# A change to a kernel

A Trainium2 kernel in Tile for eight cores. Each change is traced through the code before it is run; then its result is given, and at the end why.

## The inputs

From the reference program:

~~~python
D_MODEL = 2048
BATCH = 1
SEQ = 256
DEPTH = 1
CONV_DIM = D_MODEL
CONV_WIDTH = 3
GDN_K_HEADS = 16
GDN_V_HEADS = 32
GDN_K_DIM = D_MODEL // GDN_K_HEADS
GDN_V_DIM = D_MODEL // GDN_V_HEADS
GDN_QK_WIDTH = GDN_K_HEADS * GDN_K_DIM
GDN_V_WIDTH = GDN_V_HEADS * GDN_V_DIM
GDN_CONV_WIDTH = 4
GDN_CHUNK = 64
FOX_HEADS = 16
FOX_DIM = D_MODEL // FOX_HEADS
FOX_WIDTH = FOX_HEADS * FOX_DIM
Q_BLOCK = 128
D_FF = 4 * D_MODEL
LN_EPS = 1e-5
NORM_EPS = 1e-6
DEEPNORM_ALPHA = (2 * DEPTH) ** 0.25
DEEPNORM_BETA = (8 * DEPTH) ** -0.25
SPLIT_SIZES = (CONV_DIM, CONV_DIM, CONV_DIM,
               GDN_QK_WIDTH, GDN_QK_WIDTH, GDN_V_WIDTH, GDN_V_WIDTH,
               GDN_V_HEADS, GDN_V_HEADS,
               FOX_WIDTH, FOX_WIDTH, FOX_WIDTH, FOX_HEADS,
               D_MODEL, D_MODEL, D_MODEL)
IN_WIDTH = sum(SPLIT_SIZES)
kernel_name = 'hybrid_conv_gdn_fox_gated_merge_deepnorm_adaln'
~~~

The reference program's inputs, by name, type and shape, before any split over the cores:

~~~text
x: bfloat16 [1, 256, 2048]
c: bfloat16 [1, 2048]
w_ada: bfloat16 [1, 2048, 12288]
b_ada: bfloat16 [1, 12288]
w_in: bfloat16 [1, 2048, 26704]
conv_w: bfloat16 [1, 3, 2048]
gdn_conv_w: bfloat16 [1, 4, 6144]
gdn_a_log: bfloat16 [1, 32]
gdn_dt_bias: bfloat16 [1, 32]
gdn_norm_w: bfloat16 [1, 64]
fox_f_bias: bfloat16 [1, 16]
w_branch_a: bfloat16 [1, 2048, 2048]
w_branch_b: bfloat16 [1, 2048, 2048]
w_branch_c: bfloat16 [1, 2048, 2048]
w_o: bfloat16 [1, 2048, 2048]
ln1_g: bfloat16 [1, 2048]
ln1_b: bfloat16 [1, 2048]
w_ff1: bfloat16 [1, 2048, 8192]
w_ff2: bfloat16 [1, 8192, 2048]
ln2_g: bfloat16 [1, 2048]
ln2_b: bfloat16 [1, 2048]
~~~

## The kernel

This version passes the check below. Parts that the changes do not touch are left out, as marked.

~~~python
import itertools
import numpy as np
import ml_dtypes
from concourse import mybir, bass
BF = mybir.dt.bfloat16
FP = mybir.dt.float32
ACT = mybir.ActivationFunctionType
ALU = mybir.AluOpType
AX = mybir.AxisListType
G8 = [list(range(8))]
ALPHA = 2.0 ** 0.25
LEVELS = [2, 4, 8, 16, 32, 64]
SEC = dict(cb=0, cc=2048, ch=4096, gq=6144, gk=8192, gv=10240, gz=12288, gate=14336,
           fq=14400, fk=16448, fv=18496, ff=20544, ma=20560, mb=22608, mc=24656)
def input_shard_spec():
    s = ("core_a", "core_b", "hbm")
    return {
        "w_branch_a": (None, None, s), "w_branch_b": (None, None, s), "w_branch_c": (None, None, s),
        "w_o": (None, None, s), "w_ff1": (None, None, s), "w_ff2": (None, s, None),
        "conv_w": (None, None, s), "gdn_a_log": (None, s), "gdn_dt_bias": (None, s),
        "fox_f_bias": (None, s), "ln1_g": (None, s), "ln1_b": (None, s),
    }
def _consts():
    i = np.arange(128)
    r, c = i[:, None], i[None, :]
    low1 = ((r // 2 == c // 2) & (r % 2 == 1) & (c % 2 == 0)).astype(np.float32)
    b = [-low1, -low1.T]
    for n in LEVELS:
        m = ((r // (2 * n) == c // (2 * n)) & ((r // n) % 2 == 1) & ((c // n) % 2 == 0)).astype(np.float32)
        b.append(-m.T)
    b.append((r == c // 16) * 1.0)
    cb = np.stack(b, 1).astype(ml_dtypes.bfloat16)
    cf = ((r % 16 == c % 16) / 2048.0).astype(np.float32)
    return cb, cf
def kernel(tc, ins, outs):
    nc = tc.nc
    V, S, P, T = nc.vector, nc.scalar, nc.gpsimd, nc.tensor
    cbn, cfn = _consts()
    cb_d = nc.inline_tensor(cbn, name="cb_d")
    cf_d = nc.inline_tensor(cfn, name="cf_d")
    cs_d = nc.inline_tensor((np.arange(256)[None, :] - 112 == np.arange(128)[:, None] % 16).astype(ml_dtypes.bfloat16), name="cs_d")
    with tc.sbuf_pool(name="w", bufs=10) as wp, tc.sbuf_pool(name="k", bufs=1) as kp, tc.sbuf_pool(name="b", bufs=5) as bp, \
            tc.sbuf_pool(name="t", bufs=2) as tp, tc.psum_pool(name="mm", bufs=4) as mp, \
            tc.psum_pool(name="ms", bufs=3) as sp:
        xfull = bp.tile([128, 4256], BF, name="xfull", tag="big")[:, 0:4096].rearrange("p (n c) -> p n c", n=2)
        XQ = ((0, 4), (4, 8), (8, 12), (12, 16))
        def xload(eng, i):
            k0, k1 = XQ[i]
            eng.dma_start(out=xfull[:, :, k0 * 128:k1 * 128], in_=ins["x"][0, :, k0 * 128:k1 * 128].rearrange("(n p) c -> p n c", p=128))
        xload(S, 0)
        crow = kp.tile([16, 128], BF, name="crow")
        S.dma_start(out=crow[:], in_=ins["c"][0, :].rearrange("(k p) -> k p", p=128))
        cft = kp.tile([128, 5, 128], FP, name="cft")
        TRI = cft[:, 0, :]
        pid = nc.sync.partition_id()
        pida = nc.scalar.partition_id()
        gate = [None]
        def behind(ins):
            if gate[0] is not None:
                tc.add_manual_dep(ins.ins, gate[0].ins.name,
                                  mybir.DependencyInfo(mybir.DependencyClass.Sync, mybir.DependencyReason.DATA), reason="exchange first")
            return ins
        flight = []
        def wdma(out, src, depth=3):
            ins = behind(nc.sync.dma_start(out=out, in_=src))
            if len(flight) >= depth:
                tc.add_manual_dep(ins.ins, flight[-depth].ins.name,
                                  mybir.DependencyInfo(mybir.DependencyClass.Sync, mybir.DependencyReason.DATA), reason="bounded stream")
            flight.append(ins)
        def follow(ins):
            tc.add_manual_dep(ins.ins, flight[-2].ins.name,
                              mybir.DependencyInfo(mybir.DependencyClass.Sync, mybir.DependencyReason.DATA), reason="in the stream's order")
            return ins
        def wslot(src, name, gates=None, pieces=((0, 8), (8, 16)), depth=3):
            t = wp.tile([128, 16, 256], BF, name=name, tag="w")
            sr = src.rearrange("(kt p) c -> p kt c", p=128)
            for i, (k0, k1) in enumerate(pieces):
                if gates is not None:
                    gate[0] = gates[i]
                wdma(t[:, k0:k1, :], sr[:, k0:k1, :], depth)
            return t
        def mm_tile(name):
            return mp.tile([128, 512], FP, name=name, tag="mm")
        def big(name):
            return bp.tile([128, 4256], BF, name=name, tag="big")[:]
        def ms_tile(shape, dt, name):
            return sp.tile(shape, dt, name=name, tag="ms")
        def bc(ap, ax, shape):
            return ap.unsqueeze(ax).broadcast_to(shape)
        nstream = [0]
        def exchange(dst, src, hold=None, **pat):
            nstream[0] += 1
            st = f"x{nstream[0]}"
            if hold is not None:
                tc.hold_ready_signals(G8, hold, stream=st)
            with tc.collective(replica_groups=G8, shared_outs=[dst], sems=1, stream=st) as cc:
                inc = cc.remote_dma_broadcast_einops(dst, src, remote_sem=cc.sems[0], **pat)
                trig = cc.last_trigger.ins
                cc.wait_inc(cc.sems[0], inc, acquire=[dst])
            return trig
        def gather(dst, src, pat, hold=None, **kw):
            return exchange(dst, src, hold, repeat=pat, **kw)
        def alltoall(dst, src, pat, hold=None, **kw):
            return exchange(dst, src, hold, rearrange=pat, **kw)
        S.preload_act_table_set("natural_log_exp_and_others")
        w_ada = ins["w_ada"]
        def ada_src(s):
            return w_ada[0, :, bass.ds(pid * 256 + s * 2048, 256)]
        ada_t = [wp.tile([128, 16, 256], BF, name=f"ada{s}", tag="w") for s in range(2)]
        AQ = ((0, 6), (6, 11), (11, 14), (14, 16))
        for k0, k1 in AQ:
            for s in range(2):
                nc.sync.dma_start(out=ada_t[s][:, k0:k1, :], in_=ada_src(s)[k0 * 128:k1 * 128, :].rearrange("(kt p) c -> p kt c", p=128))
        w_in = ins["w_in"]
        for i in (1, 2, 3):
            xload(nc.sync, i)
        def sec_slot(nm, **kw):
            return wslot(w_in[0, :, bass.ds(pid * 256 + SEC[nm], 256)], "w_" + nm, **kw)
        wgt = kp.tile([128, 1536], BF, name="wgt", tag="MF")
        wgl = wgt[:, 0:160].rearrange("p (t c) -> p t c", t=2)
        vec = kp.tile([23, 256], BF, name="vec")
        gcst = kp.tile([128, 10], BF, name="gcst")
        normw = kp.tile([128, 64], BF, name="normw")
        S.dma_start(out=vec[0:6, :], in_=ins["b_ada"][0, :].rearrange("(s c) -> s c", s=6)[:, bass.ds(pida * 256, 256)])
        ones_b = kp.tile([128, 128], BF, name="ones_b")
        V.memset(ones_b[:], 1.0)
        onesf = kp.tile([128, 128], FP, name="onesf")
        V.memset(onesf[:], 1.0)
        ONESF = onesf[:]
        c128_b = kp.tile([128, 128], BF, name="c128_b")
        V.memset(c128_b[:], 128.0)
        kb = kp.tile([128, 4], FP, name="kb")
        for i, val in enumerate((1.0, 1e-6, 128e-6, 1e-5)):
            V.memset(kb[:, i:i + 1], val)
        epsr = kp.tile([128, 2], FP, name="epsr")
# ... lines 136 to 138 left out
        idt = kp.tile([128, 128], BF, name="idt")
        P.affine_select(out=idt[:], in_=ones_b[:], compare_op=ALU.is_equal, fill=0.0, base=0, pattern=[[-1, 128]], channel_multiplier=1)
        ident = idt[:]
        pidp = nc.gpsimd.partition_id()
        P.dma_start(out=vec[6:9, :], in_=ins["conv_w"][0, :, :])
        for s in range(3):
            P.dma_start(out=vec[9 + 4 * s:13 + 4 * s, :], in_=ins["gdn_conv_w"][0, :, bass.ds(pidp * 256 + s * 2048, 256)])
        for i, nm in enumerate(["ln1_g", "ln1_b"]):
            P.dma_start(out=vec[21 + i:22 + i, :], in_=ins[nm][:, :])
        wj = sp.tile([128, 512], FP, name="wj", tag="fx", bufs=1)
        def warm(n, src):
            for _ in range(n):
                T.matmul(wj[:, 0:src.free_size()], lhsT=ones_b[:], rhs=src, start=True, stop=True)
        def sigmoid(dst, src, p=128):
            S.activation(dst, src, ACT.Exp, scale=-1.0)
            S.activation(dst, dst, ACT.Ln, bias=ONE[0:p])
            S.activation(dst, dst, ACT.Exp, scale=-1.0)
        def rsqrt(dst, src, eps, scale=1.0):
            S.activation(dst, src, ACT.Ln, bias=eps, scale=scale)
            S.activation(dst, dst, ACT.Exp, scale=-0.5)
        cth = kp.tile([16, 128], FP, name="cth")
        sigmoid(cth[:], crow[:], 16)
        cact = kp.tile([16, 128], BF, name="cact")
        V.tensor_tensor(cact[:], cth[:], crow[:], op=ALU.mult)
        ps = ms_tile([128, 16], BF, "ct_ps")
        T.transpose(ps[:], cact[:], ident[0:16, 0:16])
        cT = kp.tile([128, 16], BF, name="cT")
        V.tensor_copy(cT[:], ps[:])
        cTf = kp.tile([128, 16], FP, name="cTf")
        V.tensor_copy(cTf[:], cT[:])
        xT = big("xT")[:, 0:4096].rearrange("p (k c) -> p k c", k=16)
        def xtrans(i):
            for k in range(XQ[i][0], XQ[i][1], 2):
                ps = (mm_tile if k % 4 else lambda nm: ms_tile([128, 512], FP, nm))("xt_ps")[:].bitcast(BF)[:, 0:512].rearrange("p (k c) -> p k c", k=2)
                for e in range(2):
                    for n in range(2):
                        T.transpose(ps[:, e, n * 128:(n + 1) * 128], xfull[:, n, (k + e) * 128:(k + e + 1) * 128], ident)
                (V.tensor_copy if k <= 4 else S.copy)(xT[:, k:k + 2, :], ps[:])
        vT = kp.tile([128, 2, 23], FP, name="vT")
        def col(t, i):
            return vT[:, t, i:i + 1]
        mloc = kp.tile([128, 4], FP, name="mloc")
        addc = kp.tile([1, 4], BF, name="addc")
        V.memset(addc[:], 0.0)
        V.memset(addc[:, 1:2], 1.0)
        V.memset(addc[:, 3:4], 1.0)
        aps = mm_tile("ada_ps")
        with tc.manual_schedule(engines={mybir.EngineType.PE}):
            T.matmul(aps[:, 0:4], lhsT=ones_b[0:1, :], rhs=addc[:], start=True, stop=False)
            xtrans(0)
# ... lines 189 to 210 left out
        mall = kp.tile([128, 8, 4], FP, name="mall")
        utr = gather(mall[:], mloc[:], "R p x -> S p R x")
        for kt in range(16):
            V.tensor_scalar(uT[:, kt, :], xT[:, kt, :], mall[:, kt // 2, 2 * (kt % 2) + 1:2 * (kt % 2) + 2], mall[:, kt // 2, 2 * (kt % 2):2 * (kt % 2) + 1],
                            op0=ALU.mult, op1=ALU.add)
        for c0, c1, nm in ((0, 4, "gdn_dt_bias"), (4, 6, "fox_f_bias"), (6, 10, "gdn_a_log")):
            behind(P.dma_start(out=gcst[:, c0:c1], in_=ins[nm][0, :].partition_broadcast(128)))
        xloc = kp.tile([128, 2, 256], FP, name="xloc")
        P.tensor_scalar(xloc[:], xT[:, bass.ds(pidp * 2, 2), :], ALPHA, None, op0=ALU.mult)
        yga = big("yga")[:, 0:4096].rearrange("p (R t c) -> p R t c", R=8, t=2)
        zgw = big("zgw").rearrange("p (k x) -> p k x", k=16)
        ygc, ygb = (big(nm)[:, 0:4096].rearrange("p (R t c) -> p R t c", R=8, t=2) for nm in ("ygc", "ygb"))
        KTS = list(range(16))
        def uk(kt):
            return uT[:, kt, :]
        cbt = kp.tile([128, 3 + len(LEVELS), 128], BF, name="cbt")
        tb2 = kp.tile([128, 2, 128], BF, name="tb2")
        def chan_mm(slot, t, rhs, name, n=256):
            ps = mm_tile(name)
            for kt in KTS:
                T.matmul(ps[:, 0:n], lhsT=slot[:, kt, t * 128:(t + 1) * 128], rhs=rhs(kt), start=kt == KTS[0], stop=kt == KTS[-1])
            return ps
        urhs = uk
        def gk_mm():
            pss = [mm_tile("gk") for _ in range(2)]
            for kt in KTS:
                for t in range(2):
                    T.matmul(pss[t][:, 0:256], lhsT=gk_slot[:, kt, t * 128:(t + 1) * 128], rhs=uk(kt), start=kt == 0, stop=kt == 15)
            return pss
        def conv_silu(nm, row0, dst):
            pss = gk_mm() if nm == "gk" else None
            slot = None if nm == "gk" else sec_slot(nm, pieces=((0, 4), (4, 8), (8, 16)) if nm == "gq" else ((0, 8), (8, 16)), depth=4 if nm == "gq" else 3)
            if nm == "gq":
                pss = [mm_tile("gq") for _ in range(2)]
                for k0 in (0, 8):
                    for t in range(2):
                        for kt in range(k0, k0 + 8):
                            T.matmul(pss[t][:, 0:256], lhsT=slot[:, kt, t * 128:(t + 1) * 128], rhs=uk(kt), start=kt == 0, stop=kt == 15)
            for t in range(2):
                ps = pss[t] if pss else chan_mm(slot, t, urhs, nm)
                acc = tp.tile([128, 256], FP, name="cacc", tag="cacc")
                S.activation(acc[:], ps[:, 0:256], ACT.Copy, scale=col(t, row0 + 3))
# ... lines 253 to 255 left out
                th = tp.tile([128, 256], FP, name="cth2", tag="cth2")
                sigmoid(th[:], acc[:])
                V.tensor_tensor(dst[:, t, :], th[:], acc[:], op=ALU.mult)
        k2 = kp.tile([128, 2, 256], BF, name="k2")
        q2 = kp.tile([128, 2, 256], BF, name="q2")
        v2 = kp.tile([128, 2, 256], BF, name="v2")
        kn = kp.tile([128, 2, 256], BF, name="kn")
        qn = kp.tile([128, 2, 256], BF, name="qn")
        def l2norm(src, dst, lw_, eps):
            sq = tp.tile([128, 2, 256], BF, name="sq", tag="sq")
            V.tensor_tensor(sq[:], src[:], src[:], op=ALU.mult)
            ps = ms_tile([128, 2, 256], FP, "l2_ps")
            T.matmul(ps[:], lhsT=lw_[:], rhs=sq[:], start=True, stop=True)
            rs = tp.tile([128, 2, 256], FP, name="rs", tag="t1", bufs=3)
            rsqrt(rs[:], ps[:], eps)
            V.tensor_tensor(dst[:], src[:], rs[:], op=ALU.mult)
        conv_silu("gk", 13, k2)
        conv_silu("gq", 9, q2)
        for c0, c1, src0 in ((0, 64, 14336), (64, 80, 20544)):
            behind(nc.sync.dma_start(out=wgl[:, :, c0:c1], in_=w_in[0, bass.ds(pid * 256, 256), src0:src0 + c1 - c0].rearrange("(t p) c -> p t c", p=128)))
        wgs = wgt[:, 160:320].rearrange("p (S t c) -> p S t c", S=8, t=2)
        for c0, n, l0 in ((0, 4, 0), (4, 4, 32), (8, 2, 64)):
            for t in range(2):
                wcp = P.tensor_copy(wgs[:, :, t, c0:c0 + n], wgl[:, t, l0:l0 + 8 * n].rearrange("p (S c) -> p S c", S=8))
                tc.add_manual_dep(wcp.ins, utr.name,
                                  mybir.DependencyInfo(mybir.DependencyClass.Sync, mybir.DependencyReason.DATA), reason="u first")
        wg = wgt[:, 320:480].rearrange("p (R x) -> p R x", R=8)
        alltoall(wg, wgs.rearrange("p S t c -> p S (t c)"), "R p S x -> S p R x", hold=utr)
        P.tensor_copy(zgw[:, :, 256:266], wg.rearrange("p R (t c) -> p (R t) c", t=2))
        l2norm(k2, kn, ones_b, E6)
        conv_silu("gv", 17, v2)
        l2norm(q2, qn, c128_b, E6Q)
        zsrc = w_in[0, :, bass.ds(pid * 256 + SEC["gz"], 256)].rearrange("(kt p) c -> p kt c", p=128)
        for k0 in (0, 8):
            wdma(zgw[:, k0:k0 + 8, 0:256], zsrc[:, k0:k0 + 8, :])
        zero = kp.tile([128, 128], FP, name="zero", tag="X0")
        P.memset(zero[:], 0.0)
        for i, (src, op, fill, pc, cm) in enumerate(((onesf, ALU.is_ge, 0.0, 1, -1), (zero, ALU.is_gt, 1e30, -1, 1),
                                                     (zero, ALU.is_ge, -1e30, 1, -1), (zero, ALU.is_ge, -1e30, -1, 1))):
            P.affine_select(out=cft[:, i, :], in_=src[:], compare_op=op, fill=fill, base=0, pattern=[[pc, 128]], channel_multiplier=cm)
        P.affine_select(out=tb2[:, 0, :], in_=ones_b[:], compare_op=ALU.is_ge, fill=0.0, base=0, pattern=[[1, 128]], channel_multiplier=-1)
        P.memset(tb2[:, 1, :], 1.0)
        follow(nc.sync.dma_start(out=cbt[:], in_=cb_d[:, :, :]))
        behind(S.dma_start(out=normw[:], in_=ins["gdn_norm_w"][0, :].partition_broadcast(128)))
        zs = kp.tile([128, 2, 4, 64], FP, name="zs")
        gs = kp.tile([128, 2, 10], FP, name="gs")
        for n in range(2):
            ps = ms_tile([128, 512], FP, "z_ps") if n else sp.tile([128, 512], FP, name="z_ps", tag="fx", bufs=1)
            for kt in KTS:
                T.matmul(ps[:, 0:266], lhsT=uk(kt)[:, n * 128:(n + 1) * 128], rhs=zgw[:, kt, :], start=kt == KTS[0], stop=kt == KTS[-1])
            V.tensor_copy(gs[:, n, :], ps[:, 256:266])
            th = tp.tile([128, 256], FP, name="zth", tag="cth2")
            sigmoid(th[:], ps[:, 0:256])
            zz = tp.tile([128, 256], FP, name="zz", tag="cacc")
            V.tensor_tensor(zz[:], th[:], ps[:, 0:256], op=ALU.mult)
            V.tensor_tensor(zs[:, n], zz[:].rearrange("p (h v) -> p h v", h=4),
                            bc(normw[:], 1, [128, 4, 64]), op=ALU.mult)
        beta = kp.tile([128, 2, 4], FP, name="beta")
        sigmoid(beta[:], gs[:, :, 0:4])
        sx = kp.tile([128, 2, 6], FP, name="sx")
        V.tensor_tensor(sx[:], gs[:, :, 4:10], bc(gcst[:, 0:6], 1, [128, 2, 6]), op=ALU.add)
        V.tensor_scalar(sx[:, :, 4:6], sx[:, :, 4:6], -1.0, None, op0=ALU.mult)
        ab = kp.tile([128, 2, 6], FP, name="ab")
        S.activation(ab[:], sx[:], ACT.Abs)
        ey = kp.tile([128, 2, 6], FP, name="ey")
        S.activation(ey[:], ab[:], ACT.Exp, scale=-1.0)
        wv = kp.tile([128, 2, 6], FP, name="wv")
        V.tensor_scalar(wv[:], ey[:], 1.0, None, op0=ALU.add)
        dv = kp.tile([128, 2, 6], FP, name="dv")
        V.tensor_scalar(dv[:], wv[:], -1.0, None, op0=ALU.add)
        e0 = kp.tile([128, 2, 6], FP, name="e0")
        V.tensor_scalar(e0[:], dv[:], 0.0, None, op0=ALU.is_equal)
        V.tensor_tensor(dv[:], dv[:], e0[:], op=ALU.add)
        V.reciprocal(dv[:], dv[:])
        V.tensor_tensor(dv[:], ey[:], dv[:], op=ALU.mult)
        lw = kp.tile([128, 2, 6], FP, name="lw")
        S.activation(lw[:], wv[:], ACT.Ln)
        V.tensor_tensor(lw[:], lw[:], e0[:], op=ALU.add)
        V.tensor_tensor(lw[:], lw[:], dv[:], op=ALU.mult)
        spl = kp.tile([128, 2, 6], FP, name="spl")
        V.scalar_tensor_tensor(spl[:], sx[:], 0.0, lw[:], op0=ALU.max, op1=ALU.add)
        ea = kp.tile([128, 4], FP, name="ea")
        S.activation(ea[:], gcst[:, 6:10], ACT.Exp)
        V.scalar_tensor_tensor(spl[:, :, 0:4], spl[:, :, 0:4], -1.0, bc(ea[:], 1, [128, 2, 4]), op0=ALU.mult, op1=ALU.mult)
        ghl = kp.tile([128, 2, 2, 6], BF, name="ghl")
        V.tensor_copy(ghl[:, 0], spl[:])
        V.tensor_tensor(ghl[:, 1], spl[:], ghl[:, 0], op=ALU.subtract)
        g = kp.tile([128, 2, 4], FP, name="g")
        V.tensor_copy(g[:], spl[:, :, 0:4])
        ps = ms_tile([128, 2, 8], FP, "gc_ps")
        T.matmul(ps[:, 0, :], lhsT=TRI, rhs=g[:], start=True, stop=True)
        T.matmul(ps[:, 1, :], lhsT=ONESF, rhs=g[:], start=True, stop=True)
        gcum = kp.tile([128, 2, 4], FP, name="gcum")
        V.tensor_copy(gcum[:], ps[:, 0, :].rearrange("p (n h) -> p n h", n=2))
        ngcum = kp.tile([128, 2, 4], FP, name="ngcum")
        V.tensor_scalar(ngcum[:], gcum[:], -1.0, None, op0=ALU.mult)
        ksd = kp.tile([128, 4], FP, name="ksd")
        V.tensor_tensor(ksd[:], ps[:, 1, 0:4], gcum[:, 0, :], op=ALU.subtract)
        S.activation(ksd[:], ksd[:], ACT.Exp)
        bge = kp.tile([128, 4], FP, name="bge")
        S.activation(bge[:], gcum[:, 1, :], ACT.Exp)
        V.tensor_tensor(bge[:], bge[:], beta[:, 1, :], op=ALU.mult)
        D = kp.tile([128, 2, 4, 128], BF, name="D")
        DT = kp.tile([128, 2, 4, 128], BF, name="DT")
        egb = kp.tile([128, 4, 128], BF, name="egb")
        for n in range(2):
            ps = ms_tile([128, 4, 128], FP, "gb_ps")
            with tc.manual_schedule(engines={mybir.EngineType.PE}):
                for h in range(4):
                    for x in range(2):
                        T.matmul(ps[:, h, :], lhsT=ghl[:, x, n, h:h + 1].broadcast_to([128, 128]), rhs=tb2[:, 0, :], start=x == 0, stop=x == 1)
            t1 = tp.tile([128, 4, 128], FP, name="t1", tag="t1", bufs=3)
            V.tensor_tensor(t1[:], ps[:], bc(cft[:, 1, :], 1, [128, 4, 128]), op=ALU.add)
            t2 = tp.tile([128, 4, 128], FP, name="t2", tag="t1", bufs=3)
            V.tensor_tensor(t2[:], ps[:], bc(cft[:, 2, :], 1, [128, 4, 128]), op=ALU.add)
            if n == 1:
                S.activation(egb[:], ps[:], ACT.Exp)
# ... lines 373 to 375 left out
        ktok = kp.tile([128, 2, 2, 128], BF, name="ktok")
        ps = ms_tile([128, 2, 2, 128], BF, "kt_ps")
# ... lines 378 to 381 left out
        ps = ms_tile([128, 2, 4, 64], BF, "vt2_ps")
# ... lines 383 to 385 left out
        Rv = kp.tile([128, 2, 4, 64], BF, name="Rv")
        V.tensor_tensor(Rv[:], ps[:], bc(beta[:], 3, [128, 2, 4, 64]), op=ALU.mult)
        Rw = kp.tile([128, 4, 128], BF, name="Rw")
        KS = kp.tile([128, 4, 128], BF, name="KS")
# ... lines 390 to 392 left out
        qdT = kp.tile([128, 2, 2, 128], BF, name="qdT")
        V.tensor_tensor(qdT[:], bc(qn[:, :, 128:256], 2, [128, 2, 2, 128]), egb[:].rearrange("p (j i) c -> p j i c", j=2), op=ALU.mult)
        INT = kp.tile([128, 2, 4, 128], BF, name="INT")
        Ys = []
        NL = {}
        X, Y = {}, {}
        for n in range(2):
            nsl = slice(n * 128, (n + 1) * 128)
            ps = ms_tile([128, 4, 128], FP, "kk_ps")
            for j in range(2):
                T.matmul(ps[:, j, :], lhsT=kn[:, j, nsl], rhs=kn[:, j, nsl], start=True, stop=True)
            for j in range(2):
                T.matmul(ps[:, 2 + j, :], lhsT=kn[:, j, nsl], rhs=qn[:, j, nsl], start=True, stop=True)
            L = kp.tile([128, 4, 128], BF, name=f"L{n}")
            for h in range(4):
                V.scalar_tensor_tensor(L[:, h, :], ps[:, h // 2, :], beta[:, n, h:h + 1], D[:, n, h, :], op0=ALU.mult, op1=ALU.mult)
            V.tensor_tensor(INT[:, n, :, :].rearrange("p (j i) c -> p j i c", j=2),
                            bc(ps[:, 2:4, :], 2, [128, 2, 2, 128]),
                            DT[:, n, :, :].rearrange("p (j i) c -> p j i c", j=2), op=ALU.mult)
            pt = ms_tile([128, 4, 128], BF, "lt_ps")
            for h in range(4):
                T.transpose(pt[:, h, :], L[:, h, :], ident)
            LT = kp.tile([128, 4, 128], BF, name=f"LT{n}")
            S.copy(LT[:], pt[:])
            X[n] = kp.tile([128, 4, 128], BF, name=f"X{n}")
            Y[n] = kp.tile([128, 4, 128], BF, name=f"Y{n}")
            V.tensor_tensor(X[n][:], L[:], bc(cbt[:, 0, :], 1, [128, 4, 128]), op=ALU.mult)
            V.tensor_tensor(X[n][:], X[n][:], bc(ident, 1, [128, 4, 128]), op=ALU.add)
            V.tensor_tensor(Y[n][:], LT[:], bc(cbt[:, 1, :], 1, [128, 4, 128]), op=ALU.mult)
            V.tensor_tensor(Y[n][:], Y[n][:], bc(ident, 1, [128, 4, 128]), op=ALU.add)
            for li in range(len(LEVELS)):
                NL[n, li] = kp.tile([128, 4, 128], BF, name=f"NL{n}_{li % 2}", tag=f"NL{n}_{li % 2}")
                P.tensor_tensor(NL[n, li][:], LT[:], bc(cbt[:, 2 + li, :], 1, [128, 4, 128]), op=ALU.mult)
        fq = kp.tile([128, 2, 256], BF, name="fq", tag="k2")
        fk = kp.tile([128, 2, 256], BF, name="fk", tag="q2")
        fv = kp.tile([128, 2, 256], BF, name="fv", tag="v2")
        slot = sec_slot("fq")
        for t in range(2):
            ps = chan_mm(slot, t, urhs, "fq_ps")
            S.activation(fq[:, t, :], ps[:, 0:256], ACT.Copy, scale=128.0 ** -0.5)
        slot = sec_slot("fk")
        for t in range(2):
            ps = chan_mm(slot, t, urhs, "fk_ps")
            S.copy(fk[:, t, :], ps[:, 0:256])
        slot = sec_slot("fv")
        for n in range(2):
            ps = mm_tile("fv_ps")
            for kt in KTS:
                T.matmul(ps[:, 0:256], lhsT=uk(kt)[:, n * 128:(n + 1) * 128], rhs=slot[:, kt, :], start=kt == KTS[0], stop=kt == KTS[-1])
            S.copy(fv[:, n, :], ps[:, 0:256])
        MF = kp.tile([128, 2, 384], FP, name="MF", tag="MF")
        for j in range(2):
            ps = sp.tile([128, 256], FP, name="fb_ps", tag="fx", bufs=1)
            for b, terms in enumerate((((0, 0),), ((0, 1), (1, 0)))):
                for n, m in terms:
                    for x in range(2):
                        T.matmul(ps[:, b * 128:(b + 1) * 128], lhsT=ghl[:, x, n, 4 + j:5 + j].broadcast_to([128, 128]), rhs=tb2[:, m, :],
                                 start=n == 0 and x == 0, stop=n == b and x == 1)
            V.tensor_tensor(MF[:, j, 0:128], ps[:, 0:128], cft[:, 3, :], op=ALU.add)
            S.copy(MF[:, j, 128:256], ps[:, 0:128])
            V.tensor_tensor(MF[:, j, 256:384], ps[:, 128:256], cft[:, 3, :], op=ALU.add)
        ycT = kp.tile([128, 2, 256], BF, name="ycT")
        for j in range(2):
            ps = sp.tile([128, 384], FP, name="s_ps", tag="fx", bufs=1)
            T.matmul(ps[:, 0:128], lhsT=fq[:, j, 0:128], rhs=fk[:, j, 0:128], start=True, stop=True)
            T.matmul(ps[:, 128:384], lhsT=fq[:, j, 128:256], rhs=fk[:, j, :], start=True, stop=True)
            s_ = tp.tile([128, 512], FP, name="s_", tag="t1", bufs=3)[:, 0:384]
            V.tensor_tensor(s_[:], ps[:], MF[:, j, :], op=ALU.add)
            mx = tp.tile([128, 2], FP, name="mx", tag="mx")
            V.tensor_reduce(mx[:, 0:1], s_[:, 0:128], axis=AX.X, op=ALU.max)
            V.tensor_reduce(mx[:, 1:2], s_[:, 128:384], axis=AX.X, op=ALU.max)
            V.tensor_scalar(mx[:], mx[:], -1.0, None, op0=ALU.mult)
            pe = tp.tile([128, 384], BF, name="pe", tag="pe")
            sm = tp.tile([128, 2], FP, name="sm", tag="sm")
            S.activation(pe[:, 0:128], s_[:, 0:128], ACT.Exp, bias=mx[:, 0:1], accum_out=sm[:, 0:1])
            S.activation(pe[:, 128:384], s_[:, 128:384], ACT.Exp, bias=mx[:, 1:2], accum_out=sm[:, 1:2])
            V.reciprocal(sm[:], sm[:])
            V.tensor_scalar(pe[:, 0:128], pe[:, 0:128], sm[:, 0:1], None, op0=ALU.mult)
            V.tensor_scalar(pe[:, 128:384], pe[:, 128:384], sm[:, 1:2], None, op0=ALU.mult)
            pt = sp.tile([128, 384], BF, name="pt_ps", tag="fx", bufs=1)
            for i in range(3):
                T.transpose(pt[:, i * 128:(i + 1) * 128], pe[:, i * 128:(i + 1) * 128], ident)
            pT = tp.tile([128, 512], BF, name="pT", tag="pT")
# ... lines 476 to 478 left out
            ps = sp.tile([128, 256], FP, name="fo_ps", tag="fx", bufs=1)
# ... lines 480 to 483 left out
        for li, b in enumerate(LEVELS):
            last = li == len(LEVELS) - 1
            def half(ap, e):
                return ap.rearrange("p h (k e b) -> p h k e b", e=2, b=b)[:, :, :, e, :]
            def packed(ps):
                return ps[:].rearrange("p h (k b) -> p h k b", b=b)
            for n in range(2):
                A = tp.tile([128, 4, 128], BF, name=f"A{n}", tag=f"A{n}")
# ... lines 492 to 495 left out
                S.copy(half(A[:], 0), packed(pa))
                if not last:
                    px = ms_tile([128, 4, 64], FP, "x_ps")
                    for h in range(4):
# ... lines 500 to 505 left out
        o = kp.tile([128, 2, 4, 64], FP, name="o")
        ps = ms_tile([128, 4, 64], FP, "u0_ps")
        for h in range(4):
            T.matmul(ps[:, h, :], lhsT=Y[0][:, h, :], rhs=Rv[:, 0, h, :], start=True, stop=True)
        u0 = kp.tile([128, 4, 64], BF, name="u0")
        V.tensor_copy(u0[:], ps[:])
        ps = ms_tile([128, 4, 64], FP, "u1_ps")
        for h in range(4):
            T.matmul(ps[:, h, :], lhsT=Y[1][:, h, :], rhs=Rv[:, 1, h, :], start=True, stop=True)
        u1 = kp.tile([128, 4, 64], FP, name="u1")
        S.copy(u1[:], ps[:])
        ps = ms_tile([128, 4, 128], FP, "wT_ps")
        for h in range(4):
            T.matmul(ps[:, h, :], lhsT=Rw[:, h, :], rhs=Y[1][:, h, :], start=True, stop=True)
        wT = kp.tile([128, 4, 128], BF, name="wT", tag="kn")
        S.copy(wT[:], ps[:])
        ps = ms_tile([128, 4, 64], FP, "s1_ps")
        for h in range(4):
            T.matmul(ps[:, h, :], lhsT=KS[:, h, :], rhs=u0[:, h, :], start=True, stop=True)
        s1 = kp.tile([128, 4, 64], BF, name="s1")
        V.tensor_copy(s1[:], ps[:])
        ps = ms_tile([128, 4, 64], FP, "o0_ps")
# ... lines 528 to 530 left out
        ps = ms_tile([128, 4, 64], FP, "ws_ps")
        for h in range(4):
            T.matmul(ps[:, h, :], lhsT=wT[:, h, :], rhs=s1[:, h, :], start=True, stop=True)
        vn = kp.tile([128, 4, 64], BF, name="vn")
        V.tensor_tensor(vn[:], u1[:], ps[:], op=ALU.subtract)
        ps = ms_tile([128, 4, 64], FP, "oq_ps")
# ... lines 537 to 539 left out
        ps = ms_tile([128, 4, 64], FP, "oi_ps")
# ... lines 541 to 543 left out
        osq = kp.tile([128, 2, 4, 64], FP, name="osq")
        S.activation(osq[:], o[:], ACT.Square)
        oss = kp.tile([128, 8], FP, name="oss")
# ... lines 547 to 549 left out
        yb = kp.tile([128, 8, 64], BF, name="yb", tag="ktok")
        V.tensor_tensor(yb[:], o[:].rearrange("p n h v -> p (n h) v"), bc(oss[:], 2, [128, 8, 64]), op=ALU.mult)
        ps = ms_tile([128, 2, 256], BF, "yb_ps")
# ... lines 553 to 555 left out
        ybT = kp.tile([128, 2, 256], BF, name="ybT", tag="qn")
        ybl = V.tensor_copy(ybT[:], ps[:])
        cbs = kp.tile([128, 2, 256], FP, name="cbs")
# ... lines 559 to 562 left out
        ccs = kp.tile([128, 2, 256], FP, name="ccs")
# ... lines 564 to 567 left out
        yaT = kp.tile([128, 2, 256], BF, name="yaT")
        slot = sec_slot("ch")
        for t in range(2):
            ps = chan_mm(slot, t, urhs, "ch_ps")
            V.tensor_tensor(ccs[:, t, :], ccs[:, t, :], ps[:, 0:256], op=ALU.mult)
            acc = tp.tile([128, 256], FP, name="cacc3", tag="cacc")
# ... lines 574 to 581 left out
        for nm in ("ma", "mc", "mb"):
            mg[nm] = kp.tile([128, 2, 256], BF, name="g_" + nm, tag={"ma": "egb", "mc": "L0", "mb": "L1"}[nm])
            slot = sec_slot(nm)
            for t in range(2):
                ps = chan_mm(slot, t, urhs, nm + "_ps")
                sgt = tp.tile([128, 256], FP, name="sgt", tag="cth2")
                S.activation(sgt[:], ps[:, 0:256], ACT.Exp, scale=-1.0)
                S.activation(sgt[:], sgt[:], ACT.Ln, bias=ONE)
                S.activation(mg[nm][:, t, :], sgt[:], ACT.Exp, scale=-1.0)
        macc = kp.tile([128, 2, 256], FP, name="macc", tag="cbs")
        mT = kp.tile([128, 2, 2, 128], BF, name="mT", tag="Rw")
        bslots = [wslot(ins[wn][0, :, :], wn) for wn in ("w_branch_c", "w_branch_a", "w_branch_b")]
        madd = kp.tile([128, 2, 4], FP, name="madd")
        wo_slot = wslot(ins["w_o"][0, :, :], "w_o")
        aslot = {s: wslot(ada_src(s), f"ada{s}") for s in (2, 3, 4, 5)}
        gacc = {s: tp.tile([128, 2, 256], FP, name="gacc", tag="t1", bufs=3) for s in (2, 4)}
        gacc[5] = kp.tile([128, 2, 256], FP, name="gacc5", tag="MF")
        ghi = {s: tp.tile([128, 2, 256], BF, name="ghi", tag="sq") for s in (2, 4)}
        ghi[5] = kp.tile([128, 2, 256], BF, name="ghi5", tag="NL0_0")
        PEK = {2: 6, 3: 16, 4: 0, 5: 0}
        def vec_gemv(eng, s, after):
            k0 = PEK[s]
            for kt in range(k0, 16):
                ga = gacc[s][:, kt % 2, :]
                if kt < k0 + 2:
                    op = eng.tensor_scalar(ga, aslot[s][:, kt, :], cTf[:, kt:kt + 1], None, op0=ALU.mult)
                    for a in after:
                        tc.add_manual_dep(op.ins, a.ins.name,
                                          mybir.DependencyInfo(mybir.DependencyClass.Sync, mybir.DependencyReason.DATA), reason="after the branches' inputs")
                else:
                    yield eng.scalar_tensor_tensor(ga, aslot[s][:, kt, :], cTf[:, kt:kt + 1], ga, op0=ALU.mult, op1=ALU.add)
            yield eng.tensor_tensor(gacc[s][:, 0, :], gacc[s][:, 0, :], gacc[s][:, 1, :], op=ALU.add)
# ... lines 614 to 617 left out
        def gemv(*secs):
            for s in secs:
                ps = ms_tile([128, 2], FP, "ada_ps")
                for t in range(2):
                    for kt in range(PEK[s]):
                        T.matmul(ps[:, t:t + 1], lhsT=aslot[s][:, kt, t * 128:(t + 1) * 128], rhs=cT[:, kt:kt + 1], start=kt == 0, stop=kt == 15)
                    for x in range(2 if PEK[s] < 16 else 0):
                        T.matmul(ps[:, t:t + 1], lhsT=ghi[s][:, x, t * 128:(t + 1) * 128], rhs=ones_b[:, 0:1], start=x == 0 and PEK[s] == 0, stop=x == 1)
                V.scalar_tensor_tensor(madd[:, :, s - 2], ps[:], 1.0 if s == 4 else 0.0, vT[:, :, s], op0=ALU.add, op1=ALU.add)
        with tc.manual_schedule(engines={mybir.EngineType.PE}):
            mgt = big("mgt")[:, 0:4096].rearrange("p (h R t c) -> p h R t c", h=2, R=8, t=2)
            mls = []
            Gp = kp.tile([128, 2], FP, name="Gp")
            g1G = kp.tile([128, 2], FP, name="g1G")
            Bp = kp.tile([128, 2], FP, name="Bp")
            xlocG = kp.tile([128, 2, 256], FP, name="xlocG", tag="ccs")
            for hf in range(2):
                hs = slice(hf * 128, hf * 128 + 128)
                with tc.manual_schedule(engines={mybir.EngineType.DVE}):
                    for bi, (nm, yg) in enumerate((("mc", ygc), ("ma", yga), ("mb", ygb))):
                        if hf == 1 and bi == 1:
                            gemv(2)
                        for t in range(2):
                            ps = chan_mm(bslots[bi], t, lambda kt: yg[:, kt // 2, kt % 2, hs], "br_" + nm, n=128)
                            if bi == 0:
                                V.tensor_tensor(macc[:, t, hs], mg[nm][:, t, hs], ps[:, 0:128], op=ALU.mult)
                                [next(side, None) for _ in range(2)]
                                continue
                            tm = tp.tile([128, 128], FP, name="tm", tag="tm")
                            V.tensor_tensor(tm[:], mg[nm][:, t, hs], ps[:, 0:128], op=ALU.mult)
                            mlast = V.tensor_tensor(mT[:, hf, t, :] if bi == 2 else macc[:, t, hs], macc[:, t, hs], tm[:], op=ALU.add)
                            if hf == 0 or bi < 2:
                                [next(side, None) for _ in range(2)]
                    mls.append(mlast)
                gather(mgt[:, hf], mT[:, hf], "R p t c -> S p R t c", hold=tb)
            gemv(4)
            V.tensor_tensor(Gp[:], vT[:, :, 21], madd[:, :, 2], op=ALU.mult)
            V.tensor_tensor(g1G[:], madd[:, :, 0], Gp[:], op=ALU.mult)
            for t in range(2):
                S.activation(xlocG[:, t, :], xloc[:, t, :], ACT.Copy, scale=Gp[:, t:t + 1])
            z = kp.tile([128, 2, 256], FP, name="z", tag="D")
            zz = kp.tile([128, 2, 2, 128], BF, name="zzs", tag="zs")
            zq = kp.tile([128, 2, 128], FP, name="zq", tag="osq")
            zG = [kp.tile([128, 2, 128 + 2 * hf], BF, name=f"zG{hf}") for hf in range(2)]
            zgb = big("zGg")
            zGg = [zgb[:, 0:2048].rearrange("p (R t c) -> p R t c", R=8, t=2), zgb[:, 2048:4128].rearrange("p (R t c) -> p R t c", R=8, t=2)]
            zls = {}
            for hf in range(2):
                hs = slice(hf * 128, hf * 128 + 128)
                for t in range(2):
                    ps = chan_mm(wo_slot, t, lambda kt: mgt[:, hf, kt // 2, kt % 2, :], "wo_ps", n=128)
                    zls[hf] = V.scalar_tensor_tensor(zG[hf][:, t, 0:128], ps[:, 0:128], g1G[:, t:t + 1], xlocG[:, t, hs], op0=ALU.mult, op1=ALU.add)
                    V.scalar_tensor_tensor(z[:, t, hs], ps[:, 0:128], madd[:, t, 0:1], xloc[:, t, hs], op0=ALU.mult, op1=ALU.add)
                P.tensor_tensor(zz[:, hf, 0, :], z[:, 0, hs], z[:, 1, hs], op=ALU.add)
                for t in range(2):
                    S.activation(zq[:, t, :], z[:, t, hs], ACT.Square)
                P.tensor_tensor(zz[:, hf, 1, :], zq[:, 0, :], zq[:, 1, :], op=ALU.add)
                ztr = gather(zGg[hf], zG[hf][:], "R p t c -> S p R t c", hold=tb)
                if hf == 0:
                    gemv(3)
                    V.tensor_tensor(Bp[:], vT[:, :, 22], madd[:, :, 2], op=ALU.mult)
                    V.tensor_tensor(Bp[:], Bp[:], madd[:, :, 1], op=ALU.add)
                    V.tensor_copy(zG[1][:, :, 128], Gp[:])
                    V.tensor_copy(zG[1][:, :, 129], Bp[:])
            xr = kp.tile([128, 2, 256], BF, name="xr", tag="qdT")
            lnb = kp.tile([128, 2, 256], FP, name="lnb", tag="o")
            xtr = []
            fin = {}
            x1b = kp.tile([128, 2, 256], BF, name="x1b", tag="KS")
            lnr = kp.tile([8, 2, 256], BF, name="lnr")
            for i, nm in enumerate(("ln2_g", "ln2_b")):
                behind(nc.sync.dma_start(out=lnr[:, i, :], in_=ins[nm][0, :].rearrange("(b c) -> b c", b=8)))
            csel = kp.tile([128, 256], BF, name="csel")
            behind(nc.sync.dma_start(out=csel[:], in_=cs_d[:, :]))
            behind(nc.sync.dma_start(out=cft[:, 4, :], in_=cf_d[:, :]))
            def late_a():
                gemv(5)
                g2d = kp.tile([128, 2, 128], BF, name="g2d", tag="LT1")
                for t in range(2):
                    V.tensor_scalar(g2d[:, t, :], ident, madd[:, t, 3:4], None, op0=ALU.mult)
                fin["g2d"] = g2d
                ps = ms_tile([128, 2, 256], FP, "lnb_ps")
                T.matmul(ps[:], lhsT=cbt[0:8, 2 + len(LEVELS), :], rhs=lnr[:], start=True, stop=True)
                S.copy(lnb[:], ps[:])
            def late_b():
                ps = ms_tile([128, 256], FP, "g2_ps")
                for t in range(2):
                    T.matmul(ps[:, t * 128:(t + 1) * 128], lhsT=ones_b[:], rhs=fin["g2d"][:, t, :], start=True, stop=True)
                S.copy(g2l[:], ps[:])
                xtr.append(gather(g2row.rearrange("p b q c -> p b (q c)"), g2l[:], "R p c -> S p R c", hold=ztr))
            def late_c():
                x1 = kp.tile([128, 2, 256], FP, name="x1", tag="DT")
                ga1 = kp.tile([128, 2, 2], FP, name="ga1")
                V.tensor_scalar(ga1[:], vT[:, :, 21:23], ALPHA, None, op0=ALU.mult)
                for t in range(2):
                    V.tensor_tensor(x1[:, t, :], z[:, t, :], mu1[:], op=ALU.subtract)
                    V.tensor_tensor(x1[:, t, :], x1[:, t, :], rs1[:], op=ALU.mult)
                    V.tensor_scalar(x1b[:, t, :], x1[:, t, :], ga1[:, t, 0:1], ga1[:, t, 1:2], op0=ALU.mult, op1=ALU.add)
            def late_d():
                xrt = kp.tile([128, 2, 256], BF, name="xrt", tag="LT0")
                ps = ms_tile([128, 2, 256], BF, "x1_ps")
                for n in range(2):
                    for t in range(2):
                        T.transpose(ps[:, n, t * 128:(t + 1) * 128], x1b[:, t, n * 128:(n + 1) * 128], ident)
                V.tensor_copy(xrt[:], ps[:])
                xtr.append(alltoall(xr[:].rearrange("p n c -> p (n c)"), xrt[:].rearrange("p n c -> p (n c)"), "R (S a) c -> S (R a) c", hold=xtr[0]))
            hl = big("hl")[:, 0:2048].rearrange("p (f c) -> p f c", f=8)
            w1, w2 = [], []
            for j in range(4):
                w1.append(wslot(ins["w_ff1"][0, :, j * 256:(j + 1) * 256], f"ff1_{j}", gates=((ul1, ul1), (mls[0], zls[0]), (zls[1], zls[1]), (zls[1], zls[1]))[j]))
            def ff1_post(ft, ps):
                cc_ = tp.tile([128, 2], FP, name="cc_", tag="cc_")
                V.tensor_scalar(cc_[:, 0:1], ps[:, 256:257], -1.0, None, op0=ALU.mult)
                V.tensor_copy(cc_[:, 1:2], ps[:, 257:258])
                u1_ = tp.tile([128, 256], FP, name="u1_", tag="cacc")
                V.scalar_tensor_tensor(u1_[:], mu1[:], cc_[:, 0:1], ps[:, 0:256], op0=ALU.mult, op1=ALU.add)
                V.tensor_tensor(u1_[:], u1_[:], rs1[:], op=ALU.mult)
                r_ = tp.tile([128, 256], FP, name="r_", tag="cth2")
                S.activation(r_[:], u1_[:], ACT.Relu, bias=cc_[:, 1:2])
                S.activation(hl[:, ft, :], r_[:], ACT.Square)
            g2l = kp.tile([128, 256], BF, name="g2l")
            g2row = big("g2row")[:, 0:2048].rearrange("p (b q c) -> p b q c", b=8, q=4)
            def ff1_mm(ps, ft, hf):
                for kt in range(16):
                    T.matmul(ps[:, hf * 128:256 + 2 * hf] if hf else ps[:, 0:128], lhsT=w1[ft // 2][:, kt, (ft % 2) * 128:(ft % 2) * 128 + 128],
                             rhs=zGg[hf][:, kt // 2, kt % 2, :], start=kt == 0, stop=kt == 15)
            st1 = kp.tile([1, 2, 512], BF, name="st1", tag="L0")
            stl = []
            def sums(hf):
                ps = ms_tile([128, 256], FP, "l1_sps")
                T.matmul(ps[0:1, :], lhsT=ones_b[:, 0:1], rhs=zz[:, hf].rearrange("p a b -> p (a b)"), start=True, stop=True)
                V.tensor_copy(st1[:, 0, hf * 256:hf * 256 + 256], ps[0:1, :])
                stl.append(V.tensor_tensor(st1[:, 1, hf * 256:hf * 256 + 256], ps[0:1, :], st1[:, 0, hf * 256:hf * 256 + 256], op=ALU.subtract))
            pss = [mm_tile("ff1_ps") for _ in range(4)]
            for hf in range(2):
                for ft in range(4):
                    if hf == 0 and ft == 1:
                        sums(0)
                    if hf == 0 and ft == 2:
                        sums(1)
                        sg1 = kp.tile([16, 512], BF, name="sg1", tag="L1")
# ... lines 759 to 761 left out
            for j in range(4):
                slot = wp.tile([128, 2, 2048], BF, name=f"ff2_{j}", tag="w")
                for t in range(2):
                    if j == 1:
                        gate[0] = stl[1]
                    wdma(slot[:, t, :], ins["w_ff2"][0, j * 256 + t * 128:j * 256 + t * 128 + 128, :])
                w2.append(slot)
            for _ in vec_gemv(V, 5, (stl[1],)):
# ... lines 770 to 772 left out
            mu1 = kp.tile([128, 256], FP, name="mu1", tag="X0")
            rs1 = kp.tile([128, 256], FP, name="rs1", tag="X1")
            va1 = kp.tile([128, 256], FP, name="va1", tag="Y0")
# ... lines 776 to 784 left out
            for ft in range(4, 8):
                ps = ms_tile([128, 512], FP, "ff1_ps") if ft == 4 else mm_tile("ff1_ps")
                for hf in range(2):
                    ff1_mm(ps, ft, hf)
# ... lines 789 to 793 left out
            pzt = wp.tile([128, 2, 4, 8, 64], BF, name="pzt", tag="w")
            rect = wp.tile([128, 2, 4, 8, 64], BF, name="rect", tag="w")
            ogt = wp.tile([128, 2, 8, 256], BF, name="ogt", tag="w")
            def ff2_step(ps, n, q, ft, bs=8, b0=0):
                rhs = w2[ft // 2][:, ft % 2, :].rearrange("p (b q c) -> p b q c", b=8, q=4)[:, b0:b0 + bs, q, :]
                T.matmul(ps[:, 0:64 * bs].rearrange("p (b c) -> p b c", b=bs), lhsT=hl[:, ft, n * 128:(n + 1) * 128], rhs=rhs, start=ft == 0, stop=ft == 7)
            def evac(ps, n, q, bs=8, b0=0):
                return V.tensor_tensor(pzt[:, n, q, b0:b0 + bs, :], ps[:, 0:64 * bs].rearrange("p (b c) -> p b c", b=bs), g2row[:, b0:b0 + bs, q, :], op=ALU.mult)
            def ff2_mm(n, q, bs=8, b0=0, mid=None):
                ps = mm_tile("ff2_ps")
                for ft in range(8):
                    ff2_step(ps, n, q, ft, bs, b0)
                    if ft == 4 and mid is not None:
                        mid()
                return evac(ps, n, q, bs, b0)
            def send(n, q0, q1):
                dst, src = (tl[:, n, q0:q1].rearrange("p q b c -> p (q b c)") for tl in (rect, pzt))
                alltoall(dst, src, "R (S a) x -> S (R a) x", hold=xtr[-1])
            state = {}
            def sum_mm(n, ps, q0, q1):
                for q in range(q0, q1):
                    cs = slice(q * 64, (q + 1) * 64)
                    for b in range(8):
                        T.matmul(ps[:, cs], lhsT=csel[:, 112 - 16 * b:240 - 16 * b], rhs=rect[:, n, q, b, :], start=b == 0, stop=b == 7)
            def summed(n, ps, q0, q1):
                if n not in state:
                    state[n] = (tp.tile([128, 256], FP, name="z2", tag="cacc"), tp.tile([128, 256], FP, name="sq_", tag="cth2"))
                z2, sq_ = state[n]
                cs = slice(q0 * 64, q1 * 64)
                st = tp.tile([128, 2], FP, name="st", tag=f"st{q0}")
                V.scalar_tensor_tensor(z2[:, cs], ps[:, cs], 1.0, xr[:, n, cs], op0=ALU.mult, op1=ALU.add, accum_out=st[:, 0:1])
                V.scalar_tensor_tensor(sq_[:, cs], z2[:, cs], 1.0, z2[:, cs], op0=ALU.mult, op1=ALU.mult, accum_out=st[:, 1:2])
                return st
            def finish(n, sts):
                z2, sq_ = state[n]
                ps = ms_tile([128, 2], FP, "st_ps")
                for i, st in enumerate(sts):
                    T.matmul(ps[:], lhsT=cft[:, 4, :], rhs=st[:], start=i == 0, stop=i == len(sts) - 1)
                mv = tp.tile([128, 2], FP, name="mv", tag="mv")
                vr = tp.tile([128, 2], FP, name="vr", tag="vr")
                with tc.manual_schedule(engines={mybir.EngineType.DVE}):
# ... lines 835 to 839 left out
                    yt = tp.tile([128, 256], BF, name="yt", tag="yt")
                    V.scalar_tensor_tensor(yt[:], sq_[:], vr[:, 1:2], lnb[:, 1, :], op0=ALU.mult, op1=ALU.add)
                return yt
            def store(n, yt, np_):
                for g_ in range(np_):
                    nb = 8 // np_
                    ps_, bs = slice(g_ * 16 * nb, (g_ + 1) * 16 * nb), slice(g_ * nb, (g_ + 1) * nb)
                    gather(ogt[:, n, bs], yt[ps_], "R (b a) c -> S (R a) b c", hold=xtr[-1], sizes={"b": nb})
                    d = (nc.sync, S)[n * (g_ % 2)].dma_start(out=outs[0][0, n * 128:(n + 1) * 128, bs.start * 256:bs.stop * 256],
                                                   in_=ogt[:, n, bs].rearrange("p b c -> p (b c)"))
                    if n == 0:
                        n0st.append(d)
            n0st = []
            late_c()
            ps0 = [(mm_tile if q < 2 else lambda nm: ms_tile([128, 512], FP, nm))("ff2_ps") for q in range(4)]
            for ft in range(6):
                for q in range(4):
# ... lines 857 to 879 left out
            for st_ in n0st:
                tc.add_manual_dep(st_.ins, last.ins.name,
                                  mybir.DependencyInfo(mybir.DependencyClass.Sync, mybir.DependencyReason.DATA), reason="exchange first")
            send(1, 3, 4)
            sp2 = ms_tile([128, 256], FP, "sum_ps")
# ... lines 885 to 890 left out
~~~

## The check

Each version is built for the chip and then run in the instruction-level simulator with its race detector on. The run must end, and the outputs must be finite and agree with the reference within bounds. A version can fail by a data race, a semaphore race, a deadlock, NaN or inf, wrong values, a read of memory that it has not written, or a refusal by the build. The simulator fills memory that was never written with NaN and refuses most reads of bytes that still belong to an earlier tile. Tile gives a tile its slot at its first write; tiles of one tag take their slots in the order in which the code first writes them, while other ready work may be reordered; a deadlock over slots is found when the kernel is built.

## Change 1, to the kernel above

~~~diff
--- before.py
+++ after.py
@@ -295,15 +295,18 @@
             P.affine_select(out=cft[:, i, :], in_=src[:], compare_op=op, fill=fill, base=0, pattern=[[pc, 128]], channel_multiplier=cm)
         P.affine_select(out=tb2[:, 0, :], in_=ones_b[:], compare_op=ALU.is_ge, fill=0.0, base=0, pattern=[[1, 128]], channel_multiplier=-1)
         P.memset(tb2[:, 1, :], 1.0)
-        follow(nc.sync.dma_start(out=cbt[:], in_=cb_d[:, :, :]))
         behind(S.dma_start(out=normw[:], in_=ins["gdn_norm_w"][0, :].partition_broadcast(128)))
         zs = kp.tile([128, 2, 4, 64], FP, name="zs")
         gs = kp.tile([128, 2, 10], FP, name="gs")
         for n in range(2):
-            ps = ms_tile([128, 512], FP, "z_ps") if n else sp.tile([128, 512], FP, name="z_ps", tag="fx", bufs=1)
+            ps = mm_tile("z_ps") if n else sp.tile([128, 512], FP, name="z_ps", tag="fx", bufs=1)
             for kt in KTS:
                 T.matmul(ps[:, 0:266], lhsT=uk(kt)[:, n * 128:(n + 1) * 128], rhs=zgw[:, kt, :], start=kt == KTS[0], stop=kt == KTS[-1])
-            V.tensor_copy(gs[:, n, :], ps[:, 256:266])
+            gcp = V.tensor_copy(gs[:, n, :], ps[:, 256:266])
+            if n == 0:
+                cld = P.dma_start(out=cbt[:], in_=cb_d[:, :, :])
+                tc.add_manual_dep(cld.ins, gcp.ins.name,
+                                  mybir.DependencyInfo(mybir.DependencyClass.Sync, mybir.DependencyReason.DATA), reason="not yet needed")
             th = tp.tile([128, 256], FP, name="zth", tag="cth2")
             sigmoid(th[:], ps[:, 0:256])
             zz = tp.tile([128, 256], FP, name="zz", tag="cacc")
@@ -686,10 +689,10 @@
             x1b = kp.tile([128, 2, 256], BF, name="x1b", tag="KS")
             lnr = kp.tile([8, 2, 256], BF, name="lnr")
             for i, nm in enumerate(("ln2_g", "ln2_b")):
-                behind(nc.sync.dma_start(out=lnr[:, i, :], in_=ins[nm][0, :].rearrange("(b c) -> b c", b=8)))
+                follow(nc.sync.dma_start(out=lnr[:, i, :], in_=ins[nm][0, :].rearrange("(b c) -> b c", b=8)))
             csel = kp.tile([128, 256], BF, name="csel")
-            behind(nc.sync.dma_start(out=csel[:], in_=cs_d[:, :]))
-            behind(nc.sync.dma_start(out=cft[:, 4, :], in_=cf_d[:, :]))
+            follow(nc.sync.dma_start(out=csel[:], in_=cs_d[:, :]))
+            follow(nc.sync.dma_start(out=cft[:, 4, :], in_=cf_d[:, :]))
             def late_a():
                 gemv(5)
                 g2d = kp.tile([128, 2, 128], BF, name="g2d", tag="LT1")
~~~

### Trace

1. The hunks, in order.
   - Hunk 1a drops the `cbt` load from the SP queue, where it was tied to `flight[-2]`.
   - Hunk 1b moves `z_ps` for `n == 1` from PSUM tag `ms` (3 slots) to tag `mm` (4 slots). The `n == 0` tile stays on `fx` (1 slot).
   - Hunk 1c names the `gs` copy `gcp`. At `n == 0` it issues the `cbt` load from GpSimd, with a Sync dependency on that copy.
   - Hunk 2 changes the loads of `lnr` (two), `csel` and `cft[:, 4, :]` from `behind` (dependency on `gate[0]`) to `follow` (dependency on `flight[-2]`).

2. Does removing the SP load take something away that others wait on? `follow` adds a dependency and returns its instruction; it does not append to `flight`. Only `wdma` appends. The indices `flight[-depth]` and `flight[-2]` seen by later loads are therefore unchanged, and no later printed line names the removed instruction.

3. Who writes `cbt` before its first read? The one printed writer is now `cld = P.dma_start(out=cbt[:], in_=cb_d[:, :, :])`, in the `n == 0` trip. The printed readers are `cbt[:, 0, :]` and `cbt[:, 1, :]` in the X and Y products, `cbt[:, 2 + li, :]` in the `NL` products, and `cbt[0:8, 2 + len(LEVELS), :]` in `late_a`. All come later in the code than the z loop. Between the old place and the new one stand only the `normw` load, the two tile calls and the first z group, and none of them reads `cbt`. Tile therefore records write then read and emits the wait on the DMA's completion. The tile is written once, ahead of every printed reader, so no earlier reader is overtaken.

4. Is the new DMA legal on GpSimd? `_consts` stacks two masks, six levels and one selector, which is 9 planes. `cb` is [128, 9, 128] bf16, and `cbt` is `[128, 3 + len(LEVELS), 128]` = [128, 9, 128] in BF. The dtypes agree, so there is no cast. Each partition takes 9 × 128 × 2 = 2304 contiguous bytes, 128 rows in all. Source is DRAM and destination is SBUF. The Trainium skill's DMA page gives plain DMAs issued from GpSimd as the software-generated path, and this is one.
   That path can be starved of descriptors while VectorE holds the shared port in a 2-port mode. The SBUF page describes this as a wait until the VectorE instruction ends, so it costs time and cannot last for ever.

5. Can `cld` stop the Pool queue in a cycle? It waits on `gcp`, which is `V.tensor_copy(gs[:, n, :], ps[:, 256:266])` at `n == 0`.
   - `gcp` needs the 16 matmuls into the `fx` tile.
   - Those need `zgw[:, :, 0:256]` from two SP loads, and `zgw[:, :, 256:266]` from `P.tensor_copy(zgw[:, :, 256:266], ...)`.
   - That copy is on Pool too, and it needs the alltoall into `wg`, whose source `wgs` is filled by Pool copies that wait for `utr`.

   Could `cld` stand ahead of that Pool copy and block it? The copy is an ancestor of `cld` through zgw, the matmuls and `gcp`, so an order that respects dependencies puts it first. The same holds for the `wgs` copies and the exchange.

6. What of Pool work that is not an ancestor? The `affine_select` fills of `cft` and `tb2`, and the `memset` of `zero`, may sit on either side. If they sit behind `cld`, they wait until `gcp` ends. `gcp` reads only the z PSUM tile, which needs `zgw` and `uT`, so nothing in `cft` or `tb2` feeds it. Pool successors such as the `NL` products read `cbt` and must wait anyway.
   Across cores, the wait hangs on the `wg` alltoall. Its sends on each core depend on `wgs`, and `wgs` does not depend on `cld`. A core stopped at `cld` has already supplied what its peers need for that exchange. No ring closes.

7. Does the second z tile fit in `mm`? `mm_tile` gives [128, 512] fp32, which is 2048 bytes and one bank, the same shape as before. The banks are 4 (`mm`) + 3 (`ms`) + 1 (`fx`) = 8, the full PSUM, and no slot is added. The group writes columns 0:266 in one bank with start at kt 0 and stop at kt 15. Its readers are `gcp`, the sigmoid's Exp and the `zz` product, all through the same `ps`.

8. Does the new slot order in `mm` close a cycle? Before it come two `gk`, two `gq` and two `gv` tiles; after it the two `fq_ps`, two `fk_ps` and two `fv_ps`. Tiles of a tag are first written in code order, so `fq_ps` now waits for the first z matmul at `n == 1`. The z group needs `zgw` and `uT`; the slot it takes is freed by readers in `conv_silu` (partly left out) of `gq` or `gk`, which precede it. The gz loads are bounded by earlier `flight` entries, and the `fq` load comes after them in `flight`. Nothing in z waits for fq, fk or fv. At the last trip, with the slots full, the release of z needs only VectorE and ScalarE reads, and these wait on no later `mm` tile.

9. Does the `ms` chain lose something it needed? The next tiles there are `gc_ps`, two `gb_ps` and so on. With one tile fewer between the `l2_ps` tiles and `gc_ps`, later tiles may reuse different slots, but each slot's reuse still waits for the release of its former tile. `gc_ps` reads `g`, which comes from `gs` through `spl`. Both halves of `gs` are written under the same name, by `gcp` at n = 0 and n = 1.

10. What is `flight[-2]` at hunk 2? The last printed `wslot` calls before it are `w_o` and then `ada2` to `ada5`, two pieces each. After `ada5`, `flight[-1]` is rows 8:16 and `flight[-2]` is rows 0:8 of `ada5`. The `w1` loads come further down. Lines 614 to 617 are left out, so an added load there is not visible; the printed lines give the first piece of `ada5`.

11. Can those four loads hang the SP queue? They wait for the first `ada5` piece. In tag `w` (10 slots), counting ada0 as 0, `ada5` is tile 21 and the first `ff1` tile is 22. `ada5` needs slots freed by the section weights up to about `ma`, which are consumed by matmuls, in `chan_mm` or in loops of their own. None of that reads `lnr`, `csel` or `cft[:, 4, :]`. Those are first read in `late_a`, `sum_mm` and `finish`, after the branches. If SP stalls on the wait, the later `ff1` loads are delayed, but the awaited DMA does not depend on them.

12. Does losing the `gate[0]` edge expose a byte? `lnr` and `csel` have fresh tags with one tile each, so no former tenant exists there. `cft[:, 4, :]` is a plane that the four `affine_select` fills (planes 0 to 3) never touch; its reader is `lhsT=cft[:, 4, :]` in `finish`, later in the code. The gate's stated reason is "exchange first", an ordering of traffic. The waits on data come from Tile's own tracking of these tiles. Shapes and dtypes of these loads are unaltered.

13. Weighing. No printed path reaches a cycle, an unwritten read or an illegal operand. The riskiest new access is the GpSimd load of `cbt` held behind `gcp`. It is closed by `P.tensor_copy(zgw[:, :, 256:266], ...)` being its ancestor on Pool, and by every `cbt` reader standing after `cld` in the code. A smaller doubt is the slot order in `mm` and the unseen lines 614 to 617. The forecast is that this version passes, with only timing moved.

Verdict before the run: it passes the check (chance of passing: 91 in 100).

### Result

The version passed the check.

## Why change 1 passed

A near version read memory that it had not written, or went out of bounds:

~~~text
concourse.bass_interp.WorkerFailure: Worker process crashed during simulation: 1 (exit code 1), 2 (exit code 1), 3 (exit code 1), 4 (exit code 1), 5 (exit code 1), 6 (exit code 1), 7 (exit code 1), 8 (exit code 1)
Worker 1 raised RuntimeError: Attempt to read data for sbuf tensor cbt_353 (id: 37) accessed memory that's uninitialized
(The other workers' errors are in this exception's `raised`, and on stderr.)
~~~

From that version to this one:

~~~diff
--- before.py
+++ after.py
@@ -303,5 +303,9 @@
             for kt in KTS:
                 T.matmul(ps[:, 0:266], lhsT=uk(kt)[:, n * 128:(n + 1) * 128], rhs=zgw[:, kt, :], start=kt == KTS[0], stop=kt == KTS[-1])
-            V.tensor_copy(gs[:, n, :], ps[:, 256:266])
+            gcp = V.tensor_copy(gs[:, n, :], ps[:, 256:266])
+            if n == 0:
+                cld = P.dma_start(out=cbt[:], in_=cb_d[:, :, :])
+                tc.add_manual_dep(cld.ins, gcp.ins.name,
+                                  mybir.DependencyInfo(mybir.DependencyClass.Sync, mybir.DependencyReason.DATA), reason="not yet needed")
             th = tp.tile([128, 256], FP, name="zth", tag="cth2")
             sigmoid(th[:], ps[:, 0:256])
@@ -431,5 +435,4 @@
             S.activation(fq[:, t, :], ps[:, 0:256], ACT.Copy, scale=128.0 ** -0.5)
         slot = sec_slot("fk")
-        follow(nc.sync.dma_start(out=cbt[:], in_=cb_d[:, :, :]))
         for t in range(2):
             ps = chan_mm(slot, t, urhs, "fk_ps")
~~~

The change moves the sole printed write of `cbt`, so the easiest break is a load that comes after its readers in the code. It goes into the `n == 0` trip: `cld = P.dma_start(out=cbt[:], in_=cb_d[:, :, :])`. The first printed readers follow, the products with `bc(cbt[:, 0, :], ...)`, `bc(cbt[:, 1, :], ...)` and `bc(cbt[:, 2 + li, :], ...)`. Tile derives dependencies from the traced accesses, so these readers wait for the load.

The near version had `follow(nc.sync.dma_start(out=cbt[:], ...))` after `slot = sec_slot("fk")`, behind those products. They then had no earlier write to wait for, and the load became a write after the reads. Its message names `cbt_353` as uninitialized. It does not name the reading instruction; likely it is one of those products.

The rule combines Tile's tracking of accesses in code order with the message's refusal of unwritten bytes.

The added wait closes no cycle: `gcp` needs the `fx` matmuls, these need `zgw`, and the Pool copy into `zgw[:, :, 256:266]` is thereby an ancestor of `cld`. The `mm` tile is one bank, as the `ms` one was. The loads given `follow` wait for a weight load that needs none of their data.

The trace in hindsight. The forecast was right. Step 3 decided it, by placing `cld` before every printed reader; step 5 rightly ruled out a Pool cycle. One detail in step 3 is false: "stand only the `normw` load, the two tile calls and the first z group" omits `gcp` and the z loop's PSUM tile call; neither reads `cbt`. The other recounts hold: 9 planes, 2304 bytes, 4 + 3 + 1 = 8 banks. Tile 21 for `ada5` in step 11 assumes left-out slots for gk, cb and cc. Step 8 leans on partly left-out `conv_silu`, step 10 on the unseen lines 614 to 617. The pass settles the doubts about `mm` order and those lines for the check, not for the chip.

To carry over. When the only load of a constant tile is moved, check that it still precedes every reader in code order, and that any dependency added to it waits on nothing that its own queue must supply later.
